# A change to a kernel

A Trainium2 kernel in Tile. Each change is traced through the code before it is run; then its result is given, and at the end why.

## The inputs

From the reference program:

~~~python
D_MODEL = 1024
BATCH = 1
SEQ = 256
DEPTH = 1
MOBA_HEAD_DIM = 64
MOBA_HEADS = (D_MODEL // 2) // MOBA_HEAD_DIM
MOBA_WIDTH = MOBA_HEADS * MOBA_HEAD_DIM
MOBA_BLOCK = 256
MOBA_TOPK = 3
Q_BLOCK = 128
GLA_HEADS = 4
GLA_VAL_DIM = (D_MODEL // 2) // GLA_HEADS
GLA_KEY_DIM = GLA_VAL_DIM // 2
GLA_VWIDTH = GLA_HEADS * GLA_VAL_DIM
GLA_KWIDTH = GLA_HEADS * GLA_KEY_DIM
GLA_GATE_RANK = 16
GLA_GATE_TAU = 16.0
GLA_CHUNK = 64
MIX_WIDTH = MOBA_WIDTH + GLA_VWIDTH
IN_COLS = 3 * MOBA_WIDTH + 2 * GLA_KWIDTH + 2 * GLA_VWIDTH + GLA_GATE_RANK
D_FF = 256 * ((8 * D_MODEL // 3 + 255) // 256)
CONV_WIDTH = 3
ROPE_THETA = 10000.0
EPS = 1e-6
kernel_name = "hymba_moba_gla_convglu"
_drawn_inputs = setup_inputs
def setup_inputs(seed: int = 0) -> dict:
    key = jax.random.key(seed)
    ks = jax.random.split(key, 16)
    f32 = jnp.float32
    D, L = D_MODEL, DEPTH
    nrm = lambda k, shape, fan: jax.random.normal(k, shape, f32) * (fan ** -0.5)
    return {
        "x": jax.random.normal(ks[0], (BATCH, SEQ, D), f32),
        "attn_norm_g": 1.0 + 0.02 * jax.random.normal(ks[1], (L, D), f32),
        "w_in": nrm(ks[2], (L, D, IN_COLS), D),
        "w_gate_up": nrm(ks[3], (L, GLA_GATE_RANK, GLA_KWIDTH), GLA_GATE_RANK),
        "b_gate": 0.1 * jax.random.normal(ks[4], (L, GLA_KWIDTH), f32),
        "gla_norm_g": 1.0 + 0.02 * jax.random.normal(ks[5], (L, GLA_HEADS, GLA_VAL_DIM), f32),
        "w_out": nrm(ks[6], (L, MIX_WIDTH, D), MIX_WIDTH),
        "ffn_norm_g": 1.0 + 0.02 * jax.random.normal(ks[7], (L, D), f32),
        "w_ffn_up": nrm(ks[8], (L, D, 2 * D_FF), D),
        "conv_w": nrm(ks[9], (L, CONV_WIDTH, 2 * D_FF), CONV_WIDTH),
        "conv_b": 0.02 * jax.random.normal(ks[10], (L, 2 * D_FF), f32),
        "w_ffn_down": nrm(ks[11], (L, D_FF, D), D_FF),
        "final_norm_g": 1.0 + 0.02 * jax.random.normal(ks[12], (D,), f32),
    }
def setup_inputs(seed=0):
    import zlib
    import numpy as np
    out = dict(_drawn_inputs(seed))
    spreads = {}
    factors = {'attn_norm_g': 2.83,
     'b_gate': 3.184,
     'gla_norm_g': 6.462,
     'ffn_norm_g': 4.105,
     'conv_b': 4.192,
     'final_norm_g': 2.892}
    for name, (base, spread) in spreads.items():
        noise = np.random.default_rng([zlib.crc32(name.encode()), seed]).standard_normal(out[name].shape)
        drawn = base * np.exp(spread * noise) if base else spread * noise
        out[name] = __import__('jax').numpy.asarray(drawn.astype(out[name].dtype))
    for name, factor in factors.items():
        out[name] = (out[name] * factor).astype(out[name].dtype)
    return out
~~~

## The kernel

This version passes the check below. Parts that the changes do not touch are left out, as marked.

~~~python
from contextlib import ExitStack
import numpy as np
import concourse.bass as bass
import concourse.tile as tile
from concourse import mybir
from concourse._compat import with_exitstack
F32 = mybir.dt.float32
F32R = mybir.dt.float32r
I32 = mybir.dt.int32
AF = mybir.ActivationFunctionType
ALU = mybir.AluOpType
D = 1024
S = 256
KT = 8
HM, HD = 8, 64
HG, DK, DV = 4, 64, 128
RANK = 16
WARM = 7
TAU = 16.0
DFF = 2816
NP = DFF // 128
EPS = 1e-6
NG = 256 + RANK + 256
LEVELS = [32, 16, 8, 4, 2, 1, 64]
P_FG, P_BG, P_CW, P_CB = 0, 8, 10, 10 + 3 * 2 * NP
NPAR = P_CB + 2 * NP
@with_exitstack
def trunk_kernel(ctx: ExitStack, tc: tile.TileContext, xT_d, wG_d, w5_d, wo_d, up_d, dn_d,
                 par_d, gla_g_d, fin_g_d, wgu_d, cos_d, sin_d, causal_d, lvl_d, ident_d, out_d):
    nc = tc.nc
    V, A, T, DMA = nc.vector, nc.scalar, nc.tensor, nc.sync
    ctx.enter_context(tc.manual_schedule(engines={mybir.EngineType.PE}))
    const = ctx.enter_context(tc.tile_pool(name="const", bufs=1))
    ring = ctx.enter_context(tc.tile_pool(name="ring", bufs=1))
    main = ctx.enter_context(tc.tile_pool(name="main", bufs=1))
    ps_acc = ctx.enter_context(tc.tile_pool(name="ps_acc", bufs=4, space=bass.MemoryType.PSUM))
    ps_att = ctx.enter_context(tc.tile_pool(name="ps_att", bufs=4, space=bass.MemoryType.PSUM))
    def acc():
        return ps_acc.tile([128, 512], F32, name="acc")
    def att():
        return ps_att.tile([128, 512], F32, name="att")
    par = const.tile([128, NPAR], F32, name="par")
    cos = const.tile([128, S], F32, name="cos")
    sin = const.tile([128, S], F32, name="sin")
    causal = const.tile([128, 256], F32, name="causal")
    lvl = const.tile([128, len(LEVELS), 32], F32, name="lvl")
    ident = const.tile([128, 128], F32, name="ident")
    id64 = const.tile([128, 64], F32, name="id64")
    wgu = const.tile([RANK, 256], F32, name="wgu")
    ones = const.tile([128, 128], F32, name="ones")
    eps = const.tile([128, 1], F32, name="eps")
    nc.gpsimd.memset(ones, 1.0)
    nc.gpsimd.memset(eps, EPS)
    warm = const.tile([128, 128], F32, name="warm")
    V.memset(warm, 0.0)
    wp = att()
    def warming(n, w):
        for _ in range(n):
            T.matmul(wp[:, :w], warm, warm[:, :w], start=True, stop=True)
# ... lines 60 to 66 stand in the diff
            for a in range(0, self.n, self.piece):
                DMA.dma_start(self.raw[:, a:a + self.piece], self.src[:, a:a + self.piece])
# ... lines 69 to 78 stand in the diff
            self.split_hi(a, b)
            self.split_lo(a, b)
        def view(self, w):
            k = self.n // w
            return (self.hi[:, :self.n].rearrange("p (k w) -> p k w", k=k),
                    self.lo[:, :self.n].rearrange("p (k w) -> p k w", k=k))
    def mm3(out, sh, sl, mh, ml, first, last, **kw):
        T.matmul(out, sh, mh, start=first, stop=False, **kw)
        T.matmul(out, sh, ml, start=False, stop=False, **kw)
        T.matmul(out, sl, mh, start=False, stop=last, **kw)
    slots = []
    first_use = []
    for s in range(4):
        slots.append(Slot(wG_d[:, 2 * s:2 * s + 2, :].rearrange("p k w -> p (k w)"), 2 * NG))
# ... lines 93 to 99 stand in the diff
            slots.append(Slot(wo_d[kh, jg], 2048))
            first_use.append(48 + 8 * kh + 4 * jg)
    ups = []
    for i in range(NP):
        ups.append(Slot(up_d[i], 2048))
    items = slots + ups
    nload = [0]
    def load_next():
        if nload[0] < len(items):
            items[nload[0]].load()
            nload[0] += 1
    xg = main.tile([128, KT + KT * S], F32, name="xg")
    pag = xg[:, :KT]
    xT = xg[:, KT:].rearrange("p (k t) -> p k t", k=KT)
    ah = main.tile([128, KT, S], F32R, name="ah", tag="ah")
    al = main.tile([128, KT, S], F32R, name="al", tag="al")
    xsqs = main.tile([128, KT, S], F32, name="xsqs", tag="mh")
    ml = main.tile([128, KT, S], F32R, name="ml")
    rsx = main.tile([128, 8], F32, name="rsx")
    slots[0].raw = ring.tile([128, 2048], F32, name="raw", bufs=RAW)
    def load_x(q, k0, k1):
        a, b = (KT + S * k0 if k0 else 0), KT + S * k1
        q.dma_start(xg[:, a:b], xT_d[:, a:b])
    with tc.manual_schedule(engines={mybir.EngineType.Activation}):
        load_x(A, 0, 1)
        load_x(A, 1, 2)
        A.preload_act_table_set("natural_log_exp_and_others")
    for a, b in ((0, 272), (272, NG), (NG, 2 * NG)):
        DMA.dma_start(slots[0].raw[:, a:b], slots[0].src[:, a:b])
    nload[0] = 1
    load_x(DMA, 2, 4)
    load_next()
    load_x(DMA, 4, 6)
# ... lines 133 to 138 stand in the diff
                               op0=ALU.mult, op1=ALU.subtract)
    def rsqrt_t(r, ss, n, tmp):
        v, t = tmp
        V.tensor_scalar(v, ss, 1.0 / n, EPS, op0=ALU.mult, op1=ALU.add)
        A.activation(t, ss, AF.Ln, scale=1.0 / n, bias=eps)
        A.activation(r, t, AF.Exp, scale=-0.5)
        V.tensor_mul(t, r, r)
        V.scalar_tensor_tensor(t, t, -0.5, v, op0=ALU.mult, op1=ALU.mult)
        V.scalar_tensor_tensor(r, t, 1.5, r, op0=ALU.add, op1=ALU.mult)
    def rsqrt(r, ss, n, tmp):
        v, t = tmp
        V.tensor_scalar(v, ss, 1.0 / n, EPS, op0=ALU.mult, op1=ALU.add)
        V.tensor_scalar(t.bitcast(I32), v.bitcast(I32), 1, None, op0=ALU.logical_shift_right)
        yield
        V.tensor_scalar(r.bitcast(I32), t.bitcast(I32), -1.0, float(0x5F3759DF),
                        op0=ALU.mult, op1=ALU.add)
        for _ in range(3):
            V.tensor_mul(t, r, r)
            yield
            V.scalar_tensor_tensor(t, t, -0.5, v, op0=ALU.mult, op1=ALU.mult)
            V.scalar_tensor_tensor(r, t, 1.5, r, op0=ALU.add, op1=ALU.mult)
# ... lines 160 to 166 stand in the diff
    AT = at.tile([128, 8, 128], F32, name="ATf")
# ... lines 168 to 185 stand in the diff
    glag = at.tile([128, 512], F32, name="glag")
    sm = at.tile([128, 64], F32, name="sm")
    def rstd(tt):
        return rsx[:, tt:tt + 1]
    st = {}
    def xsq(n):
        A.activation(xsqs[:, 2 * n:2 * n + 2], xT[:, 2 * n:2 * n + 2], AF.Square)
    def xadd(n):
        V.tensor_add(xsqs[:, 0:2], xsqs[:, 0:2], xsqs[:, 2 * n:2 * n + 2])
    def xsum():
        s1 = at.tile([128, S], F32, name="s1")
        V.tensor_add(s1, xsqs[:, 0], xsqs[:, 1])
        st["s1"] = s1
        st["mh"] = main.tile([128, KT, S], F32R, name="mh", tag="mh")
    def xnorm():
        p = att()
        for tt in range(2):
            T.matmul(p[:, tt:tt + 1], st["s1"][:, tt * 128:(tt + 1) * 128], ones[:, 0:1],
                     start=True, stop=True)
        rsqrt_t(rsx[:, 0:2], p[:, 0:2], D, (rsx[:, 4:6], rsx[:, 6:8]))
    def xrow():
        p = att()
# ... lines 208 to 215 stand in the diff
        A.activation(gqk[:, tt, 272:528], b[:, :256], AF.Copy, scale=rstd(tt))
    def g_transpose_lr():
        p = att()
        for tt in range(2):
            T.transpose(p[:RANK, tt * 128:(tt + 1) * 128], gqk[:, tt, 256:272], ident)
# ... lines 221 to 232 stand in the diff
                               op0=ALU.mult, op1=ALU.mult)
        V.tensor_add(id64, ident[:, 0:64], ident[:, 64:128])
        dg = at.tile([128, 2, 2, 2], F32, name="dg")
# ... lines 236 to 243 stand in the diff
            T.matmul(p[:, pr * S:(pr + 1) * S], wgu[:, pr * 128:(pr + 1) * 128], lrT,
                     start=True, stop=True)
        st["z"] = p
    def g_gate():
        z = st["z"]
        e = at.tile([128, 512], F32, name="e", bufs=2)
        mn = at.tile([128, 512], F32, name="d", bufs=2)
        for pr in range(2):
            b = par[:, P_BG + pr:P_BG + pr + 1]
            A.activation(e[:, pr * S:(pr + 1) * S], z[:, pr * S:(pr + 1) * S], AF.Abs, bias=b)
            V.tensor_scalar(mn[:, pr * S:(pr + 1) * S], z[:, pr * S:(pr + 1) * S], b, 0.0,
                            op0=ALU.add, op1=ALU.min)
        A.activation(e, e, AF.Exp, scale=-1.0)
        A.activation(e, e, AF.Ln, bias=1.0)
        st["mn"], st["ln"] = mn, e
    def g_scan():
        la = at.tile([128, 512], F32, name="d", bufs=2)
        V.tensor_sub(la, st["mn"], st["ln"])
        V.tensor_tensor_scan(Gc, resets, la, 0.0, op0=ALU.mult, op1=ALU.add)
    lv = {}
    def lvl_a(l):
# ... lines 265 to 278 stand in the diff
        e = lv[l]
        kt, qt = kts[l % 2], qts[l % 2]
# ... lines 281 to 307 stand in the diff
        p = st["lv", l]
        if b == 64:
            A.activation(AT[0:64, :, 64:128], p[0:64].rearrange("p (i t) -> p i t", i=8), AF.Copy)
            return
        n = 32 // b
        o = ATd.rearrange("p i (n two b) -> p i n two b", two=2, b=b)[:, :, :, 1, :]
        m = lvl[:, l].bitcast(I32).rearrange("p (n b) -> p n b", b=b)[:, None].to_broadcast([128, 8, n, b])
        V.copy_predicated(o, m, p[:, :256].rearrange("p (i n b) -> p i n b", i=8, b=b))
    def lvl_join():
        A.activation(AT[64:128, :, 64:128], ATd[64:128], AF.Copy)
        A.activation(AT[0:64, :, 0:64], ATd[0:64], AF.Copy)
    def l128_a():
        d = at.tile([128, 2, 128], F32, name="d", bufs=2)
        e = at.tile([128, 2, 2, 128], F32, name="e", bufs=2)
        G4 = Gc.rearrange("p (a b t) -> p a b t", a=2, b=2)
        V.tensor_sub(d, G4[:, :, 0, 127:128].to_broadcast([128, 2, 128]), G4[:, :, 0, :])
        A.activation(e[:, 0], d, AF.Exp, scale=1.0 / TAU)
        A.activation(e[:, 1], G4[:, :, 1, :], AF.Exp, scale=1.0 / TAU)
        lv["128"] = e
    def l128_b():
# ... lines 328 to 336 stand in the diff
            T.matmul(p[:, pr * 256:(pr + 1) * 256], kts[1][:, pr * 128:(pr + 1) * 128],
                     qt128[:, pr].rearrange("p h t -> p (h t)"), start=True, stop=True)
        A.activation(AT01.rearrange("p a t -> p (a t)"), p, AF.Copy)
    def gv_evac(tt):
        A.activation(gv[:, tt], st["gv"][tt], AF.Copy, scale=rstd(tt))
    def gr_evac(tt):
        A.activation(gr[:, tt], st["r"][tt], AF.Silu, scale=rstd(tt))
    def g_av(tt):
        p = att()
        for h in range(HG):
            pr, hh = divmod(h, 2)
            o = p[:, h * DV:(h + 1) * DV]
            vs = slice(h * DV, (h + 1) * DV)
            if tt == 1:
                T.matmul(o, AT01[:, pr * 2 + hh], gv[:, 0, vs], start=True, stop=False)
            i = (pr * 2 + tt) * 2 + hh
            T.matmul(o, AT[:, i], gv[:, tt, vs], start=(tt == 0), stop=True)
        st["o", tt] = p
    def g_norm(tt):
        p = st["o", tt]
        c = 16 * tt
        jk = at.tile([128, 512], F32, name="e", bufs=2)
        for h in range(HG):
            A.activation(jk[:, h * DV:(h + 1) * DV], p[:, h * DV:(h + 1) * DV], AF.Square,
                         accum_out=sm[:, c + h:c + h + 1])
        rsqrt_t(sm[:, c + 4:c + 8], sm[:, c:c + 4], DV, (sm[:, c + 8:c + 12], sm[:, c + 12:c + 16]))
        y = at.tile([128, 512], F32, name="y", bufs=2)
        for h in range(HG):
            hs = slice(h * DV, (h + 1) * DV)
            V.scalar_tensor_tensor(y[:, hs], p[:, hs], sm[:, c + 4 + h:c + 5 + h], glag[:, hs],
# ... lines 367 to 377 stand in the diff
        V.tensor_mul(y, y, gr[:, tt])
        for h in range(HG):
            T.transpose(p[:, h * 128:(h + 1) * 128], y[:, h * 128:(h + 1) * 128], ident)
        pv = p.rearrange("p (h t) -> p h t", h=4)
        ts = slice(tt * 128, (tt + 1) * 128)
# ... lines 383 to 438 stand in the diff
            h = 2 * pr + hh
            pt = st["pt", h]
            o = p[64 * hh:64 * hh + 64, :S]
            vs = slice(64 * h, 64 * h + 64)
            T.matmul(o, mv[:, 0, vs], pt[:, 0:256], start=True, stop=False)
            T.matmul(p[64 * hh:64 * hh + 64, 128:256], mv[:, 1, vs], pt[:, 256:384],
                     start=False, stop=True)
        mh = st["mh"]
        A.activation(mh[:, pr], p[:, :S], AF.Copy)
        V.tensor_sub(ml[:, pr], p[:, :S], mh[:, pr])
# ... lines 449 to 510 stand in the diff
            sl.alloc()
        xsplit(k)
        if k == 1:
            xsq(0)
        sl.split(a, a + NG)
    slots[0].alloc()
    V.tensor_copy(slots[0].hi[:, :272], slots[0].raw[:, :272])
    xsplit(0)
    slots[0].split_hi(272, NG)
    slots[0].split_lo(0, 272)
    slots[0].split_lo(272, NG)
    for k in range(1, 5):
# ... lines 523 to 542 stand in the diff
    names = ["G", "q", "k", "v", "gv", "r"]
    for q in range(48):
        g, k = divmod(q, 8)
        emit(q)
        if k == 0:
            if g == 0:
                st["G"] = [(acc(), att()) for _ in range(2)]
            else:
                st[names[g]] = [acc() for _ in range(2)]
        if g == 0:
            h_, l_ = slots[k // 2].view(NG)
            kk = k % 2
        else:
# ... lines 556 to 565 stand in the diff
                for c, (c0, c1) in enumerate(((0, 272), (272, 528))):
                    for tt in range(2):
                        T.matmul(st["G"][tt][c][:, :c1 - c0], sta[:, k, tt * 128:(tt + 1) * 128],
# ... lines 569 to 575 stand in the diff
            sl = al[:, k, tt * 128:(tt + 1) * 128]
            mm3(st[names[g]][tt], sh, sl, h_[:, kk], l_[:, kk], k == 0, k == KT - 1)
    hh_ = main.tile([128, KT, S], F32R, name="hh", tag="ah")
    hl_ = main.tile([128, KT, S], F32R, name="hl", tag="al")
    wacc = [acc() for _ in range(4)]
    sq = {}
    for q in range(48, 64):
        ph, j = divmod(q - 48, 8)
        emit(q)
        if q == 56:
            ctx.enter_context(tc.manual_schedule())
        o = wacc[j % 4][:, (j // 4) * S:(j // 4 + 1) * S]
        h_, l_ = slots[14 + 2 * ph + j // 4].view(512)
        cs = slice((j % 4) * 128, (j % 4 + 1) * 128)
        for kk in range(4):
            k = 4 * ph + kk
            mm3(o, h_[:, kk, cs], l_[:, kk, cs], st["mh"][:, k], ml[:, k],
                ph == 0 and kk == 0 and j < 4, ph == 1 and kk == 3, skip_group_check=True)
        if ph == 1:
            if j == 0:
                ap_.close()
                ff = ctx.enter_context(tc.tile_pool(name="ffn", bufs=1, reuse_waits="tile"))
                sqs = ff.tile([128, KT, S], F32, name="sqs", tag="big")
            if j % 4 == 0:
                ups[j // 4].alloc()
            hT = xT
            piece = (j % 4 * 512, j % 4 * 512 + 512) if j < 6 else None
            if piece:
                ups[j // 4].split_hi(*piece)
            V.tensor_add(hT[:, j], o, xT[:, j])
            A.activation(hh_[:, j], hT[:, j], AF.Copy, scale=par[:, P_FG + j:P_FG + j + 1])
            if piece:
                ups[j // 4].split_lo(*piece)
            V.scalar_tensor_tensor(hl_[:, j], hT[:, j], par[:, P_FG + j:P_FG + j + 1], hh_[:, j],
                                   op0=ALU.mult, op1=ALU.subtract)
            A.activation(sqs[:, j], hT[:, j], AF.Square)
    downs = {}
    def dload(i):
        d = ff.tile([128, D], F32, name="draw", bufs=3)
        DMA.dma_start(d, dn_d[i])
        downs[i] = [d]
    def dhi(i):
        hi = ff.tile([128, D], F32R, name="dhi", bufs=4)
        lo = ff.tile([128, D], F32R, name="dlo", bufs=4)
        A.activation(hi, downs[i][0], AF.Copy)
        downs[i] += [hi, lo]
    def dlo(i):
        d, hi, lo = downs[i]
        V.tensor_sub(lo, d, hi)
# ... lines 625 to 629 left out
    def ffn_stat_a():
        p = acc()
        for tt in range(2):
            T.matmul(p[:, tt:tt + 1], s1[:, tt * 128:(tt + 1) * 128], ones[:, 0:1], start=True, stop=True)
        rs = ff.tile([128, 8], F32, name="rs")
        st["rs"] = rs
        return rsqrt(rs[:, 0:2], p[:, 0:2], D, (rs[:, 2:4], rs[:, 4:6]))
    def ffn_stat_c():
        rs = st["rs"]
        p2 = acc()
        for tt in range(2):
            T.matmul(p2[:, tt * 128:(tt + 1) * 128], rs[:, tt:tt + 1].to_broadcast([128, 128]), ident,
                     start=True, stop=True)
        A.activation(rb, p2[:, :S], AF.Copy)
    upo, cv, gg = {}, {}, {}
    SPLIT_BANKS = (0, NP - 1)
    def up_alloc(i):
        if i in SPLIT_BANKS:
            upo[i] = [att()[:, :S], att()[:, :S]]
        else:
            p = att()
            upo[i] = [p[:, :S], p[:, S:], p]
    def up_mm(i, half, ks):
        h_, l_ = ups[i].view(256)
        cs = slice(half * 128, half * 128 + 128)
        for k in ks:
            mm3(upo[i][half], h_[:, k, cs], l_[:, k, cs], hh_[:, k], hl_[:, k], k == 0, k == KT - 1)
    def conv_u(i, a):
        u = us[i % 3]
        if a is None:
            V.tensor_tensor(u[:, :, 2:], upo[i][2].rearrange("p (a t) -> p a t", a=2),
                            rb[:, None, :].to_broadcast([128, 2, S]), op=ALU.mult)
        else:
            V.tensor_mul(u[:, a, 2:], upo[i][a], rb)
    def conv_a(i, a):
        u = us[i % 3]
        if i not in cv:
            cv[i] = ff.tile([128, 2, S], F32, name="c", bufs=3)
        m = a * NP + i
        A.activation(cv[i][:, a], u[:, a, 2:], AF.Identity, bias=par[:, P_CB + m:P_CB + m + 1],
                     scale=par[:, P_CW + 2 * 2 * NP + m:P_CW + 2 * 2 * NP + m + 1])
    def conv_b(i, a):
        c, u = cv[i], us[i % 3]
        m = a * NP + i
        for w in (1, 0):
            wc = P_CW + w * 2 * NP + m
            V.scalar_tensor_tensor(c[:, a], u[:, a, w:w + S], par[:, wc:wc + 1], c[:, a],
                                   op0=ALU.mult, op1=ALU.add)
        if a == 0:
            A.activation(c[:, 0], c[:, 0], AF.Silu)
    def gate_hi(i):
        c = cv[i]
        V.tensor_mul(c[:, 0], c[:, 0], c[:, 1])
        gh = ff.tile([128, S], F32R, name="gh", bufs=4)
        gl = ff.tile([128, S], F32R, name="gl", bufs=4)
        A.activation(gh, c[:, 0], AF.Copy)
# ... lines 686 to 691 left out
    def down_mm(i, tt, n):
        gh, gl = gg[i]
        _, hi, lo = downs[i]
        ts = slice(tt * 128, (tt + 1) * 128)
        hs = slice(*PIECES[tt][n])
        mm3(dacc[tt, n], gh[:, ts], gl[:, ts], hi[:, hs], lo[:, hs], False, i == NP - 1,
            skip_group_check=True)
    def residual(tt, n):
        a, b = PIECES[tt][n]
        dacc[tt, n] = (acc() if n < 2 else att())[:, :b - a]
        for c in range(a, b, 128):
            T.matmul(dacc[tt, n][:, c - a:c - a + 128], hT[:, c // 128, tt * 128:(tt + 1) * 128],
                     ident, is_transpose=True, start=c == a, stop=False, skip_group_check=True)
    DOWN = [(tt, n) for tt in range(2) for n in range(len(PIECES[tt]))]
    def hi(n, p):
        if p == 0:
            ups[n].alloc()
        ups[n].split_hi(1024 * p, 1024 * p + 1024)
    def lo(n, p):
        ups[n].split_lo(1024 * p, 1024 * p + 1024)
# ... lines 712 to 718 left out
    for ks in (range(KT - 1), (KT - 1,)):
# ... lines 720 to 722 left out
    ups[1].split_hi(1024, 2048)
    hi(2, 0)
    ups[1].split_lo(1024, 2048)
    s1 = ff.tile([128, S], F32, name="s1")
    V.tensor_reduce(s1, sqs.rearrange("p k t -> p t k"), axis=mybir.AxisListType.X, op=ALU.add)
    hi(2, 1)
    lo(2, 0)
    lo(2, 1)
    dload(1)
    DMA.dma_start(finb, fin_g_d)
    up_alloc(1)
    up_mm(1, 0, range(KT))
    steps = ffn_stat_a()
    up_mm(1, 1, range(KT))
    hi(3, 0)
    hi(3, 1)
    for n, _ in enumerate(steps):
        if n < 4:
            ups[3].split_lo(512 * n, 512 * n + 512)
    dload(2)
    up_alloc(2)
    up_mm(2, 0, range(KT))
    hi(4, 0)
    lo(4, 0)
    hi(4, 1)
    ffn_stat_c()
    up_mm(2, 1, range(KT))
    lo(4, 1)
# ... lines 751 to 762 left out
    up_mm(3, 0, range(KT))
    up_mm(3, 1, range(KT))
    for d in DOWN:
        residual(*d)
    hi(5, 0)
# ... lines 768 to 770 left out
    lo(5, 0)
    hi(5, 1)
# ... lines 773 to 778 left out
    lo(5, 1)
# ... lines 780 to 782 left out
    for i in range(4, NP):
# ... lines 784 to 787 left out
        for half in ((0, 1) if i < NP - 1 else (1, 0)):
            up_mm(i, half, range(KT))
# ... lines 790 to 793 left out
        if nxt:
            hi(i + 2, 0)
        conv_u(i - 1, None)
        ids(i - 1)
        if nxt:
            lo(i + 2, 0)
            hi(i + 2, 1)
# ... lines 801 to 803 left out
        if nxt:
            lo(i + 2, 1)
# ... lines 806 to 837 left out
    for tt in range(2):
# ... lines 839 to 842 left out
        for n, (a, b) in enumerate(PIECES[tt]):
# ... lines 844 to 846 left out
            A.activation(jk[:, :b - a], d, AF.Square, scale=D ** -0.5, accum_out=ss)
            if n == 0:
                V.tensor_scalar(v, ss, EPS, None, op0=ALU.add)
# ... lines 850 to 854 left out
        A.activation(r, ss, AF.Abs_reciprocal_sqrt, bias=vb)
        V.tensor_scalar(vn, ss, vb, -0.5, op0=ALU.add, op1=ALU.mult)
        V.scalar_tensor_tensor(t, r, vn, r, op0=ALU.mult, op1=ALU.mult)
        V.scalar_tensor_tensor(r, t, 1.5, r, op0=ALU.add, op1=ALU.mult)
# ... lines 859 to 866 left out
def _layout(inputs):
# ... lines 868 to 885 left out
    par = f(np.concatenate(cols, axis=0).T)
# ... lines 887 to 891 left out
    cos = np.concatenate([c32, c32] * 2, axis=1).T.astype(np.float32)
    sin = np.concatenate([-s32, s32] * 2, axis=1).T.astype(np.float32)
    i = np.arange(128)
    causal = np.where(i[:, None] >= i[None, :], 0.0, -1e30).astype(np.float32)
    causal = np.concatenate([np.zeros_like(causal), causal], axis=1)
    lvl = np.zeros((128, len(LEVELS), 32), np.float32)
# ... lines 898 to 904 left out
def kernel(**inputs):
# ... lines 906 to 909 left out
    for name, a in _layout(inputs).items():
        arrays[f"in_{name}"] = a
        args.append(nc.dram_tensor(f"in_{name}", a.shape, mybir.dt.from_np(a.dtype),
                                   kind="ExternalInput").ap())
    args.append(nc.dram_tensor("out_y", (S, D), F32, kind="ExternalOutput").ap())
# ... lines 915 to 918 left out
~~~

## The check

Each version is built for the chip and then run in the instruction-level simulator with its race detector on. The run must end, and the outputs must be finite and agree with the reference within bounds. A version can fail by a data race, a semaphore race, a deadlock, NaN or inf, wrong values, a read of memory that it has not written, or a refusal by the build. The simulator fills memory that was never written with NaN and refuses most reads of bytes that still belong to an earlier tile. Tile gives a tile its slot at its first write; tiles of one tag take their slots in the order in which the code first writes them, while other ready work may be reordered; a deadlock over slots is found when the kernel is built. The race detector takes semaphore waits and drains, with what follows from them, as order. Queue order serves between TensorE's matmuls and transposes, except in the row-tile case below; on another engine it does not order a compute instruction's write after an earlier compute instruction's read, whatever the distance. It also counts as data races, when nothing orders them, two engines on one PSUM bank and 32-partition quadrant, reads included; two matmuls from different row tiles of one tiling mode into one bank and quadrant; and two Pool instructions in which different Q7 cores both read or both write the same 16 partitions, the cores being counted from each operand's start partition. A wait on an engine's compute instruction covers its earlier compute instructions. Most reads of SBUF or PSUM bytes last written under another tensor's name are refused, padding included.

## Change 1, to the kernel above

~~~diff
--- before.py
+++ after.py
@@ -60,7 +60,8 @@
     warming(WARM, 128)
     RAW, SPL = 4, 3
     class Slot:
-        def __init__(self, src, n, pieces=1):
+        def __init__(self, src, n, pieces=1, halves=False):
+            self.halves = halves
             self.src, self.n, self.piece = src, n, n // pieces
         def load(self):
             self.raw = ring.tile([128, 2048], F32, name="raw", bufs=RAW)
@@ -69,10 +70,19 @@
         def alloc(self):
             self.hi = ring.tile([128, 2048], F32R, name="hi", bufs=SPL)
             self.lo = ring.tile([128, 2048], F32R, name="lo", bufs=SPL)
+        def cut(self, t, a, b, i, gather):
+            if not self.halves:
+                return t[:, a:b]
+            if gather:
+                return t[:, a:b].rearrange("p (m r i d) -> p m r i d", r=4, i=2, d=32)[:, :, :, i]
+            return t[:, a:b].rearrange("p (m i r d) -> p m r i d", r=4, i=2, d=32)[:, :, :, i]
         def split_hi(self, a, b):
-            A.activation(self.hi[:, a:b], self.raw[:, a:b], AF.Copy)
+            for i in range(2 if self.halves else 1):
+                A.activation(self.cut(self.hi, a, b, i, False), self.cut(self.raw, a, b, i, True), AF.Copy)
         def split_lo(self, a, b):
-            V.tensor_sub(self.lo[:, a:b], self.raw[:, a:b], self.hi[:, a:b])
+            for i in range(2 if self.halves else 1):
+                V.tensor_sub(self.cut(self.lo, a, b, i, False), self.cut(self.raw, a, b, i, True),
+                             self.cut(self.hi, a, b, i, False))
             if b == self.n:
                 load_next()
         def split(self, a, b):
@@ -93,7 +103,7 @@
         first_use.append(2 * s)
     for g in range(5):
         for h in range(2):
-            slots.append(Slot(w5_d[g, h], 2048, 2 if g == 0 else 1))
+            slots.append(Slot(w5_d[g, h], 2048, 2 if g == 0 else 1, g < 2))
             first_use.append(8 * (g + 1) + 4 * h)
     for kh in range(2):
         for jg in range(2):
@@ -133,6 +143,8 @@
     load_next()
     load_x(DMA, 6, 8)
     load_next()
+    for dst, src in ((ident, ident_d), (cos, cos_d), (sin, sin_d), (par, par_d), (wgu, wgu_d)):
+        DMA.dma_start(dst, src)
     def xsplit(k):
         A.activation(ah[:, k], xT[:, k], AF.Copy, scale=pag[:, k:k + 1])
         V.scalar_tensor_tensor(al[:, k], xT[:, k], pag[:, k:k + 1], ah[:, k],
@@ -160,7 +172,7 @@
     ap_ = ctx.enter_context(ExitStack())
     at = ap_.enter_context(tc.tile_pool(name="attn", bufs=1))
     gqk = at.tile([128, 2, NG], F32, name="gqk")
-    gqT = at.tile([128, 2, S], F32, name="gqT")
+    gqP = at.tile([128, 2, 2, S], F32, name="gqP")
     gkT = at.tile([128, 2, S], F32, name="gkT")
     Gc = at.tile([128, 512], F32, name="Gc")
     ATd = at.tile([128, 8, 64], F32, name="ATd")
@@ -168,18 +180,22 @@
     AT01 = at.tile([128, 4, 128], F32, name="AT01")
     lrT = at.tile([RANK, S], F32, name="lrT")
     kts = [at.tile([128, 512], F32, name=f"kt{i}") for i in range(2)]
-    qts = [at.tile([128, 4, 2, 64], F32, name=f"qt{i}") for i in range(2)]
+    qts = [at.tile([128, 2, 256], F32, name=f"qt{i}") for i in range(2)]
     qt128 = at.tile([128, 2, 2, 128], F32, name="qt128")
     resets = at.tile([128, 512], F32, name="y", bufs=2)
     nc.gpsimd.memset(resets, 1.0)
     nc.gpsimd.memset(resets.rearrange("p (n t) -> p n t", t=128)[:, :, 0:1], 0.0)
     for i in range(2):
         nc.gpsimd.memset(kts[i], 0.0)
-        nc.gpsimd.memset(qts[i], 0.0)
-    nc.gpsimd.memset(qt128, 0.0)
+    nc.gpsimd.memset(gqP, 0.0)
     nc.gpsimd.memset(AT[64:128, :, 0:64], 0.0)
-    mqT = at.tile([128, 4, S], F32, name="mqT")
-    mkT = at.tile([128, 4, S], F32, name="mkT")
+    mqT = at.tile([128, 2, 2, S], F32, name="mqT")
+    mkT = at.tile([128, 2, 2, S], F32, name="mkT")
+    sin2 = at.tile([128, 2, S], F32, name="sin2")
+    sgn = at.tile([128, 2], F32, name="sgn")
+    for i in range(4):
+        for j in range(2):
+            nc.gpsimd.memset(sgn[32 * i:32 * i + 32, j:j + 1], 1.0 if (i + j) % 2 else -1.0)
     mv = at.tile([128, 2, 512], F32, name="mv")
     gv = at.tile([128, 2, 512], F32, name="gv")
     gr = at.tile([128, 2, 512], F32, name="gr")
@@ -208,8 +224,9 @@
         for tt in range(2):
             T.matmul(p[:, tt * 128:(tt + 1) * 128], rstd(tt).to_broadcast([128, 128]), ident,
                      start=True, stop=True)
-        for t in (cos, sin):
-            V.tensor_mul(t, t, p[:, :S])
+        V.tensor_mul(cos, cos, p[:, :S])
+        for i in range(2):
+            V.scalar_tensor_tensor(sin2[:, i], sin, sgn[:, i:i + 1], p[:, :S], op0=ALU.mult, op1=ALU.mult)
     def g_evac(tt):
         a, b = st["G"][tt]
         A.activation(gqk[:, tt, 0:272], a[:, :272], AF.Copy, scale=rstd(tt))
@@ -221,12 +238,17 @@
         A.activation(lrT, p[:RANK, :S], AF.Copy)
     def g_transpose(which):
         p = att()
-        o, dst, sc = ((0, gqT, DK ** -0.5), (272, gkT, 1.0))[which]
+        o = (0, 272)[which]
         for pr in range(2):
             for tt in range(2):
                 c = pr * S + tt * 128
                 T.transpose(p[:, c:c + 128], gqk[:, tt, o + pr * 128:o + (pr + 1) * 128], ident)
-        A.activation(dst.rearrange("p a t -> p (a t)"), p, AF.Copy, scale=sc)
+        if which:
+            A.activation(gkT.rearrange("p a t -> p (a t)"), p, AF.Copy)
+        else:
+            for h in range(2):
+                ps = slice(64 * h, 64 * h + 64)
+                A.activation(gqP[ps, h].rearrange("p a t -> p (a t)"), p[ps], AF.Copy, scale=DK ** -0.5)
     def g_diag():
         dgp = at.tile([128, 2, 256], F32, name="e", bufs=2)
         V.scalar_tensor_tensor(dgp, gqk[:, :, 0:256], DK ** -0.5, gqk[:, :, 272:528],
@@ -236,8 +258,8 @@
         for tt in range(2):
             V.tensor_reduce(dg[:, :, tt, :], dgp[:, tt].rearrange("p (a h d) -> p a h d", a=2, h=2),
                             axis=mybir.AxisListType.X, op=ALU.add)
-        for i in range(8):
-            A.activation(ATd[:, i], id64, AF.Copy, scale=dg.rearrange("p a b c -> p (a b c)")[:, i:i + 1])
+        V.tensor_tensor(ATd, id64[:, None, :].to_broadcast([128, 8, 64]),
+                        dg.rearrange("p a b (c u) -> p (a b c) u", u=1).to_broadcast([128, 8, 64]), op=ALU.mult)
     def g_gate_mm():
         p = att()
         for pr in range(2):
@@ -265,14 +287,18 @@
         b = LEVELS[l]
         d = at.tile([128, 512], F32, name="d", bufs=2)
         e = at.tile([128, 512], F32, name="e", bufs=2)
+        n = 256 // b
         dv = d.rearrange("p (n two b) -> p n two b", two=2, b=b)
+        ev = e.rearrange("p (n two b) -> p n two b", two=2, b=b)
         gvw = Gc.rearrange("p (n two b) -> p n two b", two=2, b=b)
-        n = 256 // b
         piv = gvw[:, :, 0, b - 1:b]
-        pb = piv.to_broadcast([128, n, b])
-        V.tensor_sub(dv[:, :, 0, :], pb, gvw[:, :, 0, :])
-        V.tensor_sub(dv[:, :, 1, :], gvw[:, :, 1, :], pb)
-        A.activation(e, d, AF.Exp, scale=1.0 / TAU)
+        if b == 1:
+            V.tensor_sub(dv[:, :, 1, :], gvw[:, :, 1, :], piv)
+        else:
+            V.tensor_sub(d.rearrange("p (n c) -> p n c", n=n), Gc.rearrange("p (n c) -> p n c", n=n),
+                         piv.to_broadcast([128, n, 2 * b]))
+            A.activation(ev[:, :, 0, :], dv[:, :, 0, :], AF.Exp, scale=-1.0 / TAU)
+        A.activation(ev[:, :, 1, :], dv[:, :, 1, :], AF.Exp, scale=1.0 / TAU)
         lv[l] = e
     def lvl_b(l):
         b = LEVELS[l]
@@ -281,27 +307,26 @@
         def blk(x):
             return x.rearrange("p (n two b) -> p n two b", two=2, b=b)
         gk_ = gkT.rearrange("p a t -> p (a t)")
-        gq_ = gqT.rearrange("p a t -> p (a t)")
-        V.tensor_mul(blk(kt)[:, :, 0, :], blk(gk_)[:, :, 0, :], blk(e)[:, :, 0, :])
-        for h in range(2):
-            ps = slice(64 * h, 64 * h + 64)
-            o = qt[ps, :, h, :].rearrange("p g (n b) -> p g n b", b=b)
-            q_ = gq_[ps].rearrange("p (g n two b) -> p g n two b", g=4, two=2, b=b)[:, :, :, 1, :]
-            e_ = e[ps].rearrange("p (g n two b) -> p g n two b", g=4, two=2, b=b)[:, :, :, 1, :]
-            V.tensor_mul(o, q_, e_)
+        if b > 1:
+            V.tensor_mul(blk(kt)[:, :, 0, :], blk(gk_)[:, :, 0, :], blk(e)[:, :, 0, :])
+        n = 256 // b
+        q_ = gqP.rearrange("p h a (n two b) -> p h (a n) two b", two=2, b=b)[:, :, :, 1, :]
+        V.tensor_mul(qt.rearrange("p h (n b) -> p h n b", b=b), q_,
+                     blk(e)[:, None, :, 1, :].to_broadcast([128, 2, n, b]))
     def lvl_c(l):
-        kt, qt = kts[l % 2], qts[l % 2]
+        kt = kts[l % 2] if LEVELS[l] > 1 else gkT.rearrange("p a t -> p (a t)")
+        qt = qts[l % 2]
         p = att()
         if LEVELS[l] == 64:
             for g in range(4):
                 T.matmul(p[0:64, g * 128:(g + 1) * 128], kt[:, g * 128:g * 128 + 64],
-                         qt[:, g].rearrange("p h t -> p (h t)"), start=True, stop=True)
+                         qt[:, :, g * 64:(g + 1) * 64], start=True, stop=True)
         else:
             for g in range(4):
                 for j in range(2):
                     T.matmul(p[64 * j:64 * j + 64, g * 64:(g + 1) * 64],
                              kt[:, g * 128 + 64 * j:g * 128 + 64 * j + 64],
-                             qt[:, g, :, 32 * j:32 * j + 32], start=True, stop=True)
+                             qt[:, :, g * 64 + 32 * j:g * 64 + 32 * j + 32], start=True, stop=True)
         st["lv", l] = p
     def lvl_d_(l):
         b = LEVELS[l]
@@ -328,9 +353,8 @@
         e = lv["128"]
         kt = kts[1].rearrange("p (a t) -> p a t", a=4)
         V.tensor_mul(kt[:, 0:2], gkT[:, :, 0:128], e[:, 0])
-        for h in range(2):
-            ps = slice(64 * h, 64 * h + 64)
-            V.tensor_mul(qt128[ps, :, h, :], gqT[ps, :, 128:256], e[ps, 1])
+        V.tensor_mul(qt128.rearrange("p a h t -> p h a t"), gqP[:, :, :, 128:256],
+                     e[:, None, 1].to_broadcast([128, 2, 2, 128]))
     def l128_c():
         p = att()
         for pr in range(2):
@@ -367,11 +391,10 @@
                                    op0=ALU.mult, op1=ALU.mult)
         st["y", tt] = y
     def g_tail():
-        with tc.manual_schedule(engines={mybir.EngineType.Activation}):
-            for tt in range(2):
-                g_norm(tt)
-            for tt in range(2):
-                gr_evac(tt)
+        for tt in range(2):
+            g_norm(tt)
+        for tt in range(2):
+            gr_evac(tt)
     def g_out(tt):
         p = att()
         y = st["y", tt]
@@ -383,56 +406,53 @@
         mh = st["mh"]
         A.activation(mh[:, 4:8, ts], pv, AF.Copy)
         V.tensor_sub(ml[:, 4:8, ts], pv, mh[:, 4:8, ts])
-    def rope_a(which, n):
-        qs = at.tile([128, 512], F32, name="qs", bufs=2)
-        for i in range(4):
-            a, b = 32 * i, 32 * (i ^ 1)
-            A.activation(qs[a:a + 32], st["qk"[which]][n][b:b + 32], AF.Copy)
-        st["rope", which, n] = qs.rearrange("p (a t) -> p a t", a=2)
-    def rope_b(which, n):
-        qs = st["rope", which, n]
-        o = (mqT, mkT)[which][:, 2 * n:2 * n + 2]
-        p = st["qk"[which]][n].rearrange("p (a t) -> p a t", a=2)
-        V.tensor_tensor(o, p, cos[:, None, :].to_broadcast([128, 2, S]), op=ALU.mult)
-        V.tensor_tensor(qs, qs, sin[:, None, :].to_broadcast([128, 2, S]), op=ALU.mult)
-        V.tensor_add(o, o, qs)
+    def rope(which, n):
+        p = st["qk"[which]][n]
+        o = (mqT, mkT)[which][:, n]
+        r = at.tile([128, 2, S], F32, name="ro")
+        pv = p.rearrange("p (a t) -> p a t", a=2)
+        V.tensor_tensor(r, pv, sin2, op=ALU.mult)
+        V.tensor_tensor(o, pv, cos[:, None, :].to_broadcast([128, 2, S]), op=ALU.mult)
+        for i in range(2):
+            V.tensor_add(o[:, i], o[:, i], r[:, 1 - i])
     def mv_evac(tt):
         A.activation(mv[:, tt], st["v"][tt], AF.Copy, scale=rstd(tt))
-    def m_scores(pr):
-        for hh in range(2):
-            st["s", 2 * pr + hh] = att()
+    def m_scores(n):
+        for h in range(4 * n, 4 * n + 4):
+            st["s", h] = att()
         for c0, c1 in ((0, 128), (128, 384)):
-            for hh in range(2):
-                ps = slice(64 * hh, 64 * hh + 64)
-                T.matmul(st["s", 2 * pr + hh][:, c0:c1], mqT[ps, pr, c0:c0 + 128], mkT[ps, pr, 0:c1 - c0],
-                         start=True, stop=True)
-    def m_softmax1(h):
-        with tc.high_priority():
-            p = st["s", h]
-            mx = at.tile([128, 8], F32, name="mx", bufs=4)
-            for i, (a, b) in enumerate(((0, 128), (128, 384))):
-                V.tensor_tensor_reduce(p[:, a:b], p[:, a:b], causal[:, 256 - (b - a):], 1.0, -3e38, ALU.add, ALU.max,
-                                       mx[:, i:i + 1])
-            V.tensor_scalar(mx[:, 2:4], mx[:, 0:2], -(HD ** -0.5), None, op0=ALU.mult)
-            pe = at.tile([128, 384], F32, name="pe", bufs=3)
-            for i, (a, b) in enumerate(((0, 128), (128, 384))):
-                A.activation(pe[:, a:b], p[:, a:b], AF.Exp, bias=mx[:, 2 + i:3 + i], scale=HD ** -0.5,
-                             accum_out=mx[:, 4 + i:5 + i])
-            st["mx", h], st["pe", h] = mx, pe
-    def m_softmax2(h):
+            for i in range(2):
+                for r in range(3):
+                    ps = slice(32 * r, 32 * r + 32)
+                    T.matmul(st["s", 4 * n + r][:, c0:c1], mqT[ps, n, i, c0:c0 + 128], mkT[ps, n, i, 0:c1 - c0],
+                             start=i == 0, stop=i == 1, tile_position=(32 * r, 0))
+    def m_max(h):
+        p = st["s", h]
+        mx = at.tile([128, 8], F32, name="mx", bufs=4)
+        for i, (a, b) in enumerate(((0, 128), (128, 384))):
+            V.tensor_tensor_reduce(p[:, a:b], p[:, a:b], causal[:, 256 - (b - a):], -(HD ** -0.5), 3e38,
+                                   ALU.add, ALU.min, mx[:, i:i + 1])
+        st["mx", h] = mx
+    def m_exp(h):
+        p, mx = st["s", h], st["mx", h]
+        pe = at.tile([128, 384], F32, name="pe", bufs=3)
+        for i, (a, b) in enumerate(((0, 128), (128, 384))):
+            A.activation(pe[:, a:b], p[:, a:b], AF.Exp, bias=mx[:, i:i + 1], scale=-1.0,
+                         accum_out=mx[:, 4 + i:5 + i])
+        st["pe", h] = pe
+    def m_div(h):
         mx, pe = st["mx", h], st["pe", h]
         V.reciprocal(mx[:, 6:8], mx[:, 4:6])
         A.activation(pe[:, 0:128], pe[:, 0:128], AF.Copy, scale=mx[:, 6:7])
         V.tensor_scalar(pe[:, 128:384], pe[:, 128:384], mx[:, 7:8], None, op0=ALU.mult)
     def m_pt(h):
-        with tc.high_priority():
-            p = att()
-            pe = st["pe", h]
-            for c in range(3):
-                T.transpose(p[:, c * 128:(c + 1) * 128], pe[:, c * 128:(c + 1) * 128], ident)
-            pt = at.tile([128, 384], F32, name="pt", bufs=3)
-            A.activation(pt, p[:, :384], AF.Copy)
-            st["pt", h] = pt
+        p = att()
+        pe = st["pe", h]
+        for c in range(3):
+            T.transpose(p[:, c * 128:(c + 1) * 128], pe[:, c * 128:(c + 1) * 128], ident)
+        pt = at.tile([128, 384], F32, name="pt", bufs=3)
+        A.activation(pt, p[:, :384], AF.Copy)
+        st["pt", h] = pt
     def m_av(pr):
         p = att()
         for hh in range(2):
@@ -449,62 +469,63 @@
     plan = {}
     def on(q, f, *a):
         plan.setdefault(q, []).append((f, a))
-    for dst, src, q in ((ident, ident_d, 1), (par, par_d, 3), (wgu, wgu_d, 4), (cos, cos_d, 4),
-                        (sin, sin_d, 4), (lvl, lvl_d, 10), (causal, causal_d, 14), (glag, gla_g_d, 24)):
-        on(q, DMA.dma_start, dst, src)
-    on(9, xnorm)
-    on(10, xrow)
-    for tt in range(2):
-        on(16, rope_a, 0, tt)
-        on(24, rope_a, 1, tt)
-    on(10, g_evac, 0)
-    on(10, g_evac, 1)
-    on(10, g_transpose_lr)
-    on(11, g_transpose, 0)
-    on(11, g_transpose, 1)
-    on(16, g_diag)
-    on(12, g_gate_mm)
-    on(12, g_gate)
-    on(14, g_scan)
-    for l in range(7):
-        b = 21 + 11 * l // 4
-        on(b, lvl_a, l)
-        on(b + 1, lvl_b, l)
-        on(b + 4, lvl_c, l)
-        on(b + 5, lvl_d_, l)
-    on(b + 5, lvl_join)
-    on(39, l128_a)
-    on(42, l128_b)
-    on(44, l128_c)
-    for tt in range(2):
-        on(19 + 3 * tt, rope_b, 0, tt)
-        on(27 + tt, rope_b, 1, tt)
-        on(32, mv_evac, tt)
-        on(40, gv_evac, tt)
-    for h in range(HM):
-        b = 30 + 3 * h // 2
-        if h % 2 == 0:
-            on(b, m_scores, h // 2)
-        on(b + 1, m_softmax1, h)
-        on(b + 2, m_softmax2, h)
-        on(b + 4, m_pt, h)
-        if h % 2:
-            on(b + 7, m_av, h // 2)
-    on(46, g_av, 0)
-    on(46, g_av, 1)
-    on(49, g_tail)
-    for tt in range(2):
-        on(53 + tt, g_out, tt)
-    for n, sl in enumerate(slots[5:], 5):
-        q0 = first_use[n]
-        qa = max(0, q0 - 7)
-        if n >= SPL:
-            qa = max(qa, first_use[n - SPL + 1])
-        on(qa, sl.alloc)
-        on(qa, sl.split, 0, sl.n // 2)
-        on(qa + (3 if q0 - qa > 4 else 1), sl.split, sl.n // 2, sl.n)
-    first = ExitStack()
-    first.enter_context(tc.manual_schedule(engines={mybir.EngineType.Activation, mybir.EngineType.DVE}))
+    def hi(n, *ps):
+        for p in ps:
+            if p == 0:
+                slots[n].alloc()
+            slots[n].split_hi(1024 * p, 1024 * p + 1024)
+    def lo(n, *ps):
+        for p in ps:
+            slots[n].split_lo(1024 * p, 1024 * p + 1024)
+    def do(*fs):
+        for f, *a in fs:
+            f(*a)
+    for q, f in (
+            (2, lambda: do((gsplit, 6), (xsq, 2), (gsplit, 7), (xsq, 3))),
+            (4, lambda: do((hi, 4, 0), (lo, 4, 0), (xadd, 1), (xadd, 2), (xadd, 3), (xsum,), (hi, 4, 1), (lo, 4, 1))),
+            (6, lambda: do((hi, 5, 0, 1),)),
+            (9, lambda: do((xnorm,), (lo, 5, 0), (g_evac, 0), (g_evac, 1), (hi, 6, 0), (lo, 5, 1))),
+            (10, lambda: do((DMA.dma_start, lvl, lvl_d))),
+            (11, lambda: do((xrow,),)),
+            (12, lambda: do((g_transpose_lr,), (g_transpose, 0), (g_transpose, 1), (hi, 6, 1), (lo, 6, 0))),
+            (13, lambda: do((g_gate_mm,), (g_gate,))),
+            (14, lambda: do((g_scan,), (lo, 6, 1), (hi, 7, 0), (DMA.dma_start, causal, causal_d))),
+            (15, lambda: do((g_diag,), (hi, 7, 1))),
+            (16, lambda: do((lvl_a, 0), (lo, 7, 0), (hi, 8, 0))),
+            (17, lambda: do((rope, 0, 0),)),
+            (18, lambda: do((lvl_a, 1), (lvl_b, 0), (lo, 7, 1), (hi, 8, 1))),
+            (19, lambda: do((rope, 0, 1),)),
+            (20, lambda: do((lo, 8, 0), (lo, 8, 1), (hi, 9, 0))),
+            (21, lambda: do((lvl_c, 0), (lvl_b, 1), (lvl_a, 2), (hi, 9, 1))),
+            (23, lambda: do((lvl_d_, 0), (lvl_b, 2))),
+            (24, lambda: do((lvl_c, 1), (lo, 9, 0), (hi, 10, 0), (lvl_a, 3), (DMA.dma_start, glag, gla_g_d))),
+            (25, lambda: do((rope, 1, 0), (lvl_d_, 1), (hi, 10, 1))),
+            (26, lambda: do((rope, 1, 1),)),
+            (27, lambda: do((lvl_c, 2), (lo, 9, 1), (lvl_d_, 2))),
+            (28, lambda: do((lo, 10, 0), (hi, 11, 0))),
+            (29, lambda: do((m_scores, 0), (m_max, 0), (m_exp, 0), (m_max, 1), (m_exp, 1), (m_div, 0))),
+            (30, lambda: do((m_max, 2), (m_exp, 2), (m_div, 1), (m_max, 3), (m_exp, 3), (m_div, 2))),
+            (31, lambda: do((m_pt, 0), (lvl_b, 3), (m_div, 3), (lvl_a, 4), (hi, 11, 1), (lo, 10, 1))),
+            (32, lambda: do((m_pt, 1), (lvl_c, 3), (mv_evac, 0), (mv_evac, 1), (lvl_b, 4))),
+            (33, lambda: do((m_pt, 2), (m_pt, 3), (lvl_d_, 3), (hi, 12, 0), (lo, 11, 0))),
+            (34, lambda: do((lvl_c, 4), (m_av, 0), (lo, 11, 1), (lvl_d_, 4), (lvl_a, 5), (hi, 12, 1))),
+            (35, lambda: do((m_av, 1), (lvl_b, 5))),
+            (36, lambda: do((lvl_c, 5), (m_scores, 1), (m_max, 4), (m_exp, 4), (m_max, 5), (m_exp, 5), (m_div, 4))),
+            (37, lambda: do((m_max, 6), (m_exp, 6), (m_div, 5), (m_max, 7), (m_exp, 7), (m_div, 6), (lo, 12, 0))),
+            (38, lambda: do((m_pt, 4), (m_div, 7), (lvl_d_, 5), (lvl_join,), (hi, 13, 0), (lo, 12, 1))),
+            (39, lambda: do((m_pt, 5), (lvl_a, 6))),
+            (40, lambda: do((m_pt, 6), (m_pt, 7), (gv_evac, 0), (gv_evac, 1), (lvl_b, 6), (lo, 13, 0), (hi, 13, 1))),
+            (41, lambda: do((lvl_c, 6), (m_av, 2), (lvl_d_, 6), (l128_a,))),
+            (42, lambda: do((m_av, 3), (l128_b,), (lo, 13, 1), (hi, 14, 0))),
+            (44, lambda: do((l128_c,), (lo, 14, 0), (hi, 14, 1), (lo, 14, 1))),
+            (46, lambda: do((g_av, 0), (g_av, 1), (g_norm, 0), (g_norm, 1), (hi, 15, 0), (lo, 15, 0))),
+            (47, lambda: do((gr_evac, 0), (gr_evac, 1), (hi, 15, 1), (lo, 15, 1))),
+            (49, lambda: do((hi, 16, 0), (lo, 16, 0), (hi, 16, 1), (lo, 16, 1))),
+            (50, lambda: do((g_out, 0),)),
+            (51, lambda: do((g_out, 1),)),
+            (53, lambda: do((hi, 17, 0), (lo, 17, 0), (hi, 17, 1), (lo, 17, 1)))):
+        on(q, f)
+    ctx.enter_context(tc.manual_schedule(engines={mybir.EngineType.Activation, mybir.EngineType.DVE}))
     def gsplit(k):
         sl, a = slots[k // 2], NG * (k % 2)
         if k % 2 == 0:
@@ -523,20 +544,6 @@
         gsplit(k)
     xsq(1)
     gsplit(5)
-    def first_group(q):
-        if q == 1:
-            gsplit(6)
-            xsq(2)
-            gsplit(7)
-            xsq(3)
-        if q == 3:
-            slots[4].alloc()
-            slots[4].split(0, 1024)
-            for n in range(1, 4):
-                xadd(n)
-            xsum()
-            slots[4].split(1024, 2048)
-            first.close()
     def emit(q):
         for f, a in plan.get(q, []):
             f(*a)
@@ -556,10 +563,11 @@
             h_, l_ = slots[4 + 2 * (g - 1) + k // 4].view(512)
             kk = k % 4
         if g in (1, 2):
-            for pr in range(4):
-                cs = slice(pr * 128, pr * 128 + 128)
-                mm3(st[names[g]][pr // 2][:, (pr % 2) * S:(pr % 2 + 1) * S], h_[:, kk, cs], l_[:, kk, cs],
-                    ah[:, k], al[:, k], k == 0 and pr % 2 == 0, k == KT - 1, skip_group_check=True)
+            for n in range(2):
+                for i in range(2):
+                    cs = slice(n * 256 + i * 128, n * 256 + i * 128 + 128)
+                    mm3(st[names[g]][n][:, i * S:(i + 1) * S], h_[:, kk, cs], l_[:, kk, cs], ah[:, k], al[:, k],
+                        k == 0 and i == 0, k == KT - 1, skip_group_check=True)
             continue
         if g == 0:
             for n, (mov, sta) in enumerate(((h_, ah), (h_, al), (l_, ah))):
@@ -569,7 +577,6 @@
                                  mov[:, kk, c0:c1], start=k == 0 and n == 0, stop=k == KT - 1 and n == 2)
                 if k in (0, 1) and n != 1:
                     warming(2, 64)
-            first_group(q)
             continue
         for tt in range(2):
             sh = ah[:, k, tt * 128:(tt + 1) * 128]
~~~

### Trace

1. Hunks in order.
 - Slot: gains `halves`; `cut` permutes raw/hi/lo columns in 256-column groups.
 - Slots 4 to 7 (`g < 2`) get `halves`.
 - ident, cos, sin, par and wgu are loaded up front.
 - `gqT` becomes zero-padded `gqP [128,2,2,S]`; `qts` become `[128,2,256]`; `mqT`/`mkT` become `[128,2,2,S]`; `sin2` and `sgn` are new.
 - `xrow` scales cos and fills `sin2`.
 - `g_transpose`, `g_diag`, `lvl_a/b/c` and `l128_b` are rewritten.
 - `g_tail` loses its manual schedule.
 - `rope` replaces `rope_a`/`rope_b`, with a new tag `ro`.
 - `m_scores(n)` takes four att banks and issues 32-row tiles; softmax becomes `m_max`, `m_exp`, `m_div`.
 - The plan becomes a lambda table; ACT and DVE are manually scheduled.
 - `first_group` goes; groups 1 and 2 write the halved layout.

2. Slot permutation. For `split_hi(0,1024)`, m = 1024/256 = 4. The gather picks `(m r i d)` at i, shape [128,4,4,32]; the destination is `(m i r d)` at i, the same shape. Both i together cover all 1024 columns, so hi and lo are fully written. A 512-column k row holds two groups. In group 1 the matmul uses `cs = n*256 + i*128`, which holds half i of heads 4n..4n+3, partition = 32r+d. Output columns `i*S` hold half i. `start` is `k == 0 and i == 0` for each bank n; for i=1 the bits are clear, so it overwrites. This is consistent.

3. Rope signs. Host sin rows are -s in even 32-row groups and +s in odd ones. `sgn[g,j]` is 1.0 if (g+j) is odd, else -1.0. For j=0, g even: -1 times -s = +s; g odd: +s. For j=1: -s in both. `o[:, i] += r[:, 1 - i]` gives x0·cos - x1·s and x1·cos + x0·s. This is correct. `sgn` memsets write eight separate column/partition blocks, no byte twice, before `xrow` at q=11.

4. Could `gqP` hold unwritten halves? `nc.gpsimd.memset(gqP, 0.0)` fills it all, then ACT writes `gqP[ps, h]` for partitions 64h to 64h+63. The zero half replaces the old memset of qts. `lvl_b` writes all of `qt`: `(n b)` with n = 256/b is 256 columns for each h. `qt128` is written whole by one product of shape [128,2,2,128]. The removed memsets leave no gap.

5. Level exponents. For b=32, n=8: `Gc` viewed as [128,8,64] minus the pivot; the even half takes scale -1/TAU, the odd half +1/TAU, which matches the old signs. For b=1 the even halves of d and e are not written; `lvl_b` skips `kt` under `if b > 1`, and reads e only at index 1. `lvl_c` then uses `gkT`, fully written. Nothing unwritten is read there.

6. Plan table. Each `do(...)` receives tuples; `do((DMA.dma_start, lvl, lvl_d))` is one tuple, so it calls correctly. A later `def hi(n, p)` rebinds the name only after the q loop, once every lambda has run. `gsplit` is defined before `emit` is called.

7. Does `m_scores` write everything softmax reads? `for h in range(4 * n, 4 * n + 4): st["s", h] = att()` makes four tiles: for n=0, heads 0, 1, 2, 3. The matmuls run `for r in range(3)` with `st["s", 4 * n + r]`. First trip: c0=0, i=0, r=0,1,2 write columns 0:128 of heads 0, 1, 2. i=1 accumulates into the same ones. The second column range, 128:384, does the same. Last r is 2, partitions 64:96 of `mqT`. Partitions 96:128, head 3, are never multiplied, and no matmul names `st["s", 3]`.

8. Is head 3 nevertheless consumed? Plan q=30 holds `(m_max, 3), (m_exp, 3)`. `m_max(3)` runs `V.tensor_tensor_reduce(p[:, a:b], p[:, a:b], causal..., mx[:, i:i + 1])` with p = `st["s", 3]`. It is the first access to that tile and both reads and writes p[:, 0:128], then p[:, 128:384]. Since a slot comes with the first write, this instruction takes the bank and reads it in the same step. The bank, one of the four ps_att slots, was last written under another att tile (a warm-up, transpose or level tile). No other printed line writes `st["s", 3]`. The same holds for head 7 at q=36/37: `m_scores(1)` skips r=3 and `(m_max, 7)` reads it.

9. Could a different event come first? PSUM banks: heads 0 to 2 have one bank each, so row tiles at 0, 32 and 64 never share a bank; i=0 and i=1 for one head use the same row tile. att slots: by q=29 the level-2 result was consumed by `lvl_d_(2)` at q=27, so four slots can come free. `pe` has 3 buffers, so `m_exp(3)` waits for `m_pt(0)`; that needs `m_div(0)`, issued earlier, and the slot of `st["s", 0]`, freed by `m_exp(0)`. No cycle appears on the printed lines.

10. Softmax algebra: op0 adds causal, scaled by -0.125, minimum gives -max; `scale=-1.0` with bias -max yields exp(s - max). The masked value +1.25e29 becomes 0. This is sound for heads that have scores.

11. Weighing. The unwritten scores of heads 3 and 7 are certain on every schedule, and head 3 at q=30 is met first. The bytes belong to an earlier tile or were never written, which the simulator refuses, before any output values are compared. A builder that rejects such a read at trace time would be the lesser alternative. The forecast is a read of memory not written under that tile.

Verdict before the run: it reads memory that it has not written, or goes out of bounds (chance of passing: 3 in 100).

### Result

The version read memory that it had not written, or went out of bounds.

~~~text
RuntimeError: Attempt to read data for psum tensor att_775 (id: 24) accessed memory that's potentially conflicting with
  - att_743 (line 41, id: 20)
~~~

## Trying a fix

Steps 7 and 8 found it: att_775 (id 24) is likely `st["s", 3]`, whose bank att_743 (id 20, line 41) last used. The repair must write heads 3 and 7. `m_scores(1)` then needs four banks, so `lvl_c(5)` has to follow the first releases.

~~~diff
--- before.py
+++ after.py
@@ -423,5 +423,5 @@
         for c0, c1 in ((0, 128), (128, 384)):
             for i in range(2):
-                for r in range(3):
+                for r in range(4):
                     ps = slice(32 * r, 32 * r + 32)
                     T.matmul(st["s", 4 * n + r][:, c0:c1], mqT[ps, n, i, c0:c0 + 128], mkT[ps, n, i, 0:c1 - c0],
@@ -511,5 +511,5 @@
             (34, lambda: do((lvl_c, 4), (m_av, 0), (lo, 11, 1), (lvl_d_, 4), (lvl_a, 5), (hi, 12, 1))),
             (35, lambda: do((m_av, 1), (lvl_b, 5))),
-            (36, lambda: do((lvl_c, 5), (m_scores, 1), (m_max, 4), (m_exp, 4), (m_max, 5), (m_exp, 5), (m_div, 4))),
+            (36, lambda: do((m_scores, 1), (m_max, 4), (m_exp, 4), (m_max, 5), (m_exp, 5), (lvl_c, 5), (m_div, 4))),
             (37, lambda: do((m_max, 6), (m_exp, 6), (m_div, 5), (m_max, 7), (m_exp, 7), (m_div, 6), (lo, 12, 0))),
             (38, lambda: do((m_pt, 4), (m_div, 7), (lvl_d_, 5), (lvl_join,), (hi, 13, 0), (lo, 12, 1))),
~~~

All four row tiles now fill their own banks before `m_max` reads them. With `lvl_c(5)` left first, head 7 would wait for `lvl_d_(5)`, which stands behind `m_max(4)` on the vector queue: a deadlock over four slots. Moved, it takes the bank that `m_exp(4)` frees. A remaining risk is another slot cycle or a wrong value that the refused read hid; the printed order shows none, so a pass is likely. Chance of passing: 85 in 100.

The patched version stopped with an error in the simulator.

~~~text
RuntimeError: Attempt to read from psum tensor acc_1092 but that data is in the middle of an accumulation group. 
~~~

### A second try, on top of the first

The first fault is gone; one that it hid now shows. The message names acc_1092, a PSUM tile read in mid-accumulation; it gives no line. The acc tiles hold the projection sums. Group g = 5, `r`, runs from q = 40 to q = 47 and stops at `k == KT - 1`, that is at q = 47. But the loop calls `emit(q)` before that step's matmuls, and the plan has `gr_evac` at 47. So `A.activation(gr[:, tt], st["r"][tt], AF.Silu, ...)` reads both sums without the last k. The new plan line for 47 set it off; the old one ran `g_tail` at 49. The other groups end at 7, 15, 23, 31 and 39 and are read from 9, 17, 25, 32 and 40. The repair must read `r` after q = 47 and before `g_out(0)` at 50 and `wacc[2]`, which needs a bank of `r`: 48 fits.

~~~diff
--- before.py
+++ after.py
@@ -520,5 +520,6 @@
             (44, lambda: do((l128_c,), (lo, 14, 0), (hi, 14, 1), (lo, 14, 1))),
             (46, lambda: do((g_av, 0), (g_av, 1), (g_norm, 0), (g_norm, 1), (hi, 15, 0), (lo, 15, 0))),
-            (47, lambda: do((gr_evac, 0), (gr_evac, 1), (hi, 15, 1), (lo, 15, 1))),
+            (47, lambda: do((hi, 15, 1), (lo, 15, 1))),
+            (48, lambda: do((gr_evac, 0), (gr_evac, 1))),
             (49, lambda: do((hi, 16, 0), (lo, 16, 0), (hi, 16, 1), (lo, 16, 1))),
             (50, lambda: do((g_out, 0),)),
~~~

At 48 all matmuls of `r` are issued, so Tile makes the evacuation wait for the closing ones. `wacc[0]` and `wacc[1]` take the banks of `gv`, freed at 40, and `wacc[2]` at q = 50 takes the first bank of `r`, freed at 48, so no slot cycle appears. `g_out(0)` still finds `gr` written. The rest of the plan reads each sum and weight slot in time; what remains is a wrong value or race that this stop hid. Chance of passing: 86 in 100.

The patched version passed the check.

The pass shows that the three changes together suffice: `range(4)`, the later `lvl_c(5)` and `gr_evac` at 48. It was not run on a chip. They cure both faults and give up only the earlier places of three calls, `lvl_c(5)` and the two of `gr_evac`. The forecast deadlock at `lvl_c(5)` was not run alone. "`lvl_c(5)` has to follow the first releases" is too strong: `lvl_c(5)` with `lvl_d_(5)` before `m_scores(1)` also leaves four banks.

## Why change 1 failed

The rule, from the message and the check, is that most reads of bytes still belonging to an earlier tile are refused. Before the change, `m_scores` made its tiles and wrote them with the same `for hh in range(2)`.

The second rule, from the second message, is that the simulator refuses here the read of the PSUM sum of `r` before the matmul that stops its group. By the Trainium skill's page on PSUM the hardware allows a synchronised read of a partial sum, so the fault on a chip is the value: `gr` would lack the last k. Before the change, `g_tail` at 49 kept the read of `r` behind it.

A chip would be harmed too: by the code, heads 3 and 7 would take softmax over leftover PSUM data.

The trace in hindsight. Steps 7 and 8 decided it and hold. The first result settles the doubt in step 11 about a builder rejecting the read: the message is a refused read, not a build refusal. The trace named head 7 as the second instance, and `range(4)` in the patched version covers both.

Two gaps remain. Step 9 counted att slots only at q=29, not the five tiles that q=36 would need once head 7 is written; no run tested that order alone. Step 6 checked how the table calls, not when, and so missed `gr_evac` at 47. The run after the first try reached that read, and the patched version has it at 48.

To carry over. When a change regroups tiles into larger sets, compare the count in the allocating loop with the count in the writing loop and in every consumer. Then recount live tiles against `bufs` at each call of the group. When it rewrites a schedule table, check that each read that needs the whole sum stands after the step that issues its last matmul.
